# A change to a kernel

A Trainium2 kernel in raw Bass. Each change is traced through the code before it is run; then its result is given, and at the end why.

## The inputs

From the reference program:

~~~python
D_MODEL = 1024
BATCH = 1
SEQ = 1024
DEPTH = 1
MIX_W = D_MODEL
M_HEADS = 4
M_HEAD_DIM = MIX_W // (2 * M_HEADS)
M_W = M_HEADS * M_HEAD_DIM
M_CHUNK = 128
CONV_K = 5
N_GATE = 4 * M_HEADS
A_HEADS = 4
A_V_DIM = (MIX_W - M_W) // A_HEADS
A_NOPE = A_V_DIM
A_ROPE = A_NOPE // 2
A_W = A_HEADS * A_V_DIM
Q_LORA = 3 * D_MODEL // 8
KV_LORA = D_MODEL // 4
ROPE_BASE = 10000.0
Q_BLOCK = 128
N_GROUPS = 4
EXP_PER_GROUP = 8
N_EXPERTS = N_GROUPS * EXP_PER_GROUP
TOP_K = 2
D_EXPERT = D_MODEL // 2
MOE_BLOCK = 128
POS_OFFSET_MAX = 1024
LN_EPS = 1e-5
RMS_EPS = 1e-6
IN_SIZES = (M_W, M_W, M_W, M_W, N_GATE, Q_LORA, KV_LORA, A_ROPE)
N_IN = 4 * M_W + N_GATE + Q_LORA + KV_LORA + A_ROPE
kernel_name = 'hymba_mlstm_mla_hmoe_deepnorm_encoder'
_drawn_inputs = setup_inputs
def setup_inputs(seed: int = 0) -> dict:
    key = jax.random.key(seed)
    ks = iter(jax.random.split(key, 48))
    f32 = jnp.float32
    L, D = DEPTH, D_MODEL
    beta = (8.0 * DEPTH) ** -0.25
    def nrm(shape, scale):
        return scale * jax.random.normal(next(ks), shape, f32)
    x = nrm((BATCH, SEQ, D), 1.0)
    c = nrm((BATCH, D), 1.0)
    positions = (jnp.arange(SEQ, dtype=jnp.int32)[None, :]
                 + jax.random.randint(next(ks), (BATCH, 1), 0, POS_OFFSET_MAX, dtype=jnp.int32))
    fb = jnp.linspace(3.0, 6.0, M_HEADS, dtype=f32)
    zb = jnp.zeros((M_HEADS,), f32)
    gate_base = jnp.stack([zb, fb, zb, fb])
    return {
        'x': x,
        'c': c,
        'positions': positions,
        'w_ada': nrm((L, D, 6 * D), 0.5 * D ** -0.5),
        'b_ada': nrm((L, 6 * D), 0.02),
        'w_in': nrm((L, D, N_IN), D ** -0.5),
        'conv_w': nrm((L, CONV_K, 2 * M_W), CONV_K ** -0.5),
        'conv_b': nrm((L, 2 * M_W), 0.02),
        'gate_b': gate_base[None] + nrm((L, 4, M_HEADS), 0.1),
        'mh_norm_g': 1.0 + nrm((L, M_W), 0.02),
        'q_norm_g': 1.0 + nrm((L, Q_LORA), 0.02),
        'kv_norm_g': 1.0 + nrm((L, KV_LORA), 0.02),
        'w_uq': nrm((L, Q_LORA, A_HEADS * (A_NOPE + A_ROPE)), Q_LORA ** -0.5),
        'w_ukv': nrm((L, KV_LORA, A_HEADS * (A_NOPE + A_V_DIM)), KV_LORA ** -0.5),
        'attn_norm_g': 1.0 + nrm((L, A_W), 0.02),
        'w_out': nrm((L, MIX_W, D), beta * MIX_W ** -0.5),
        'ln1_g': 1.0 + nrm((L, D), 0.02),
        'ln1_b': nrm((L, D), 0.02),
        'w_rg': nrm((L, D, N_GROUPS), D ** -0.5),
        'b_rg': nrm((L, N_GROUPS), 0.01),
        'w_re': nrm((L, D, N_EXPERTS), D ** -0.5),
        'b_re': nrm((L, N_EXPERTS), 0.01),
        'w_gate': nrm((L, N_EXPERTS, D, D_EXPERT), D ** -0.5),
        'w_up': nrm((L, N_EXPERTS, D, D_EXPERT), D ** -0.5),
        'w_down': nrm((L, N_EXPERTS, D_EXPERT, D), beta * D_EXPERT ** -0.5),
        'ln2_g': 1.0 + nrm((L, D), 0.02),
        'ln2_b': nrm((L, D), 0.02),
    }
def setup_inputs(seed=0):
    import zlib
    import numpy as np
    out = dict(_drawn_inputs(seed))
    spreads = {}
    factors = {'conv_b': 8.0,
     'mh_norm_g': 22.0,
     'q_norm_g': 8.0,
     'kv_norm_g': 4.097,
     'attn_norm_g': 14.253,
     'b_rg': 8.0,
     'b_re': 5.828,
     'ln2_g': 7.73,
     'ln2_b': 7.83}
    for name, (base, spread) in spreads.items():
        noise = np.random.default_rng([zlib.crc32(name.encode()), seed]).standard_normal(out[name].shape)
        drawn = base * np.exp(spread * noise) if base else spread * noise
        out[name] = jnp.asarray(drawn.astype(out[name].dtype))
    for name, factor in factors.items():
        out[name] = (out[name] * factor).astype(out[name].dtype)
    return out
~~~

## The kernel

This version passes the check below. Parts that the changes do not touch are left out, as marked.

~~~python
from contextlib import ExitStack, contextmanager
import numpy as np
import concourse.bass as bass
from concourse import mybir
F32 = mybir.dt.float32
I32 = mybir.dt.int32
ALU = mybir.AluOpType
ACT = mybir.ActivationFunctionType
AX = mybir.AxisListType.X
P = 128
D = 1024
T = 1024
TT = T // P
KD = D // P
H = 4
HD = 128
QL, KVL, RO = 384, 256, 64
# ... lines 18 to 25 left out
ASCALE = (HD + RO) ** -0.5
BIG = 1e30
EARLY = 2 * D // 512
# ... lines 29 to 36 left out
PC = 256
# ... lines 38 to 67 left out
        self.eng, self.sem, self.n, self.off = eng, sem, 0, 0
    def link(self, ins):
        ins.then_inc(self.sem, 1)
        self.n += 1
        self.eng.wait_ge(self.sem, self.off + self.n if self.n else self.off)
# ... lines 73 to 88 left out
class Kernel:
    def __init__(self, nc, ins, out):
        self.nc, self.i, self.out = nc, ins, out
        self.ctx = ExitStack()
        self.live = []
        self.scratch_dram()
    def sb(self, name, shape, dt=F32, ctx=None):
        return (ctx or self.ctx).enter_context(self.nc.sbuf_tensor(name, shape, dt))
    def sem(self, name):
        self.live.append(self.nc.alloc_semaphore(name=name))
        return self.live[-1]
# ... lines 100 to 113 left out
            self.ps = self.ctx.enter_context(nc.psum_tensor("ps", [P, 8, 512], F32))
# ... lines 115 to 153 left out
    def c(self, at, n=P, parts=P):
        return self.cst[0:parts, at:at + n]
    def keep_clocked(self, bank, n):
        for _ in range(n):
            self.nc.tensor.matmul(self.ps[:, bank, :], self.c(C_ID), self.cst[:, 0:512], start=True, stop=True)
    def project_tokens(self):
        nc, ps, cst, mod = self.nc, self.ps, self.cst, self.mod
# ... lines 161 to 170 left out
        s_v, s_one, s_zr = self.sem("proj_dve"), self.sem("ones_col"), self.sem("zero_row_ready")
# ... lines 172 to 182 left out
        with ExitStack() as x, nc.Block() as block:
# ... lines 184 to 195 left out
            ident = self.c(C_ID)
            SH, SC = 0, 1
# ... lines 198 to 222 left out
            def _(dve):
                ch = Chain(dve, s_v)
                def normed(t):
# ... lines 226 to 236 left out
                    nc.vector.tensor_scalar(xn[:, j], xs[:, j], mv[:, 0:1], ve[:, 1:2], ALU.subtract, ALU.mult).then_inc(s_xn, 1)
                    dve.wait_ge(s_xn, t + 1)
                def turned(t):
                    dve.wait_ge(s_tr, t + 1)
                    nc.vector.tensor_copy(self.uT[:, 4:KD, t * P:(t + 1) * P], ps[:, 2 * t + 1, :].rearrange("p (k t) -> p k t", k=4)).then_inc(s_ud, 1)
# ... lines 242 to 255 left out
                def values(t, n, bank):
                    dve.wait_ge(s_g[0], n)
                    nc.vector.tensor_copy(self.vaug[:, t, :, 0:HD], ps[:, bank, :].rearrange("p (h d) -> p h d", h=H)).then_inc(s_e[0], 1)
# ... lines 259 to 291 left out
            def _(act):
# ... lines 293 to 298 left out
                def partial(i):
# ... lines 300 to 303 left out
                    nc.scalar.copy(part[:, i % 2, 0:n], ps[:, 7, 0:n]).then_inc(s_part, 1)
                def std(t):
                    act.wait_ge(s_var, t + 1)
                    nc.scalar.activation(ve[:, 1:2], ve[:, 0:1], ACT.Sqrt).then_inc(s_std, 1)
                def turned(t):
                    act.wait_ge(s_tr, t + 1)
                    nc.scalar.copy(self.uT[:, 0:4, t * P:(t + 1) * P], ps[:, 2 * t, :].rearrange("p (k t) -> p k t", k=4)).then_inc(s_ua, 1)
                def modulated(t):
                    act.wait_ge(s_tr, t + 1)
                    for k in range(4):
                        op = nc.scalar.activation(self.uT[:, k, t * P:(t + 1) * P], ps[:, 0, k * P:(k + 1) * P], ACT.Identity,
                                                  bias=modc[:, SH, k:k + 1], scale=modc[:, SC, k:k + 1])
# ... lines 316 to 319 left out
                def latents(t):
                    act.wait_ge(s_g[3], t + 1)
                    nc.scalar.copy(self.ckv[:, t, :], ps[:, 5, 0:256])
                    nc.scalar.copy(self.kr[:, t, :], ps[:, 5, 256:320]).then_inc(s_e[3], 1)
                def first_latents(t):
                    at = first_at[t][3][1]
                    nc.scalar.copy(self.ckv[:, t, CKV2:KVL], ps[:, 5, at:at + KVL - CKV2])
                    nc.scalar.copy(self.kr[:, t, :], ps[:, 5, at + KVL - CKV2:at + 208]).then_inc(s_e[3], 1)
# ... lines 328 to 354 left out
            def _(pe):
# ... lines 356 to 370 left out
                def turn(t, bank):
                    pe.wait_ge(s_xn, t + 1)
                    for k in range(KD):
                        mm = nc.tensor.transpose(ps[:, bank + k // 4, (k % 4) * P:(k % 4 + 1) * P], xn[:, t % 2, k * P:(k + 1) * P], ident)
                    mm.then_inc(s_tr, 1)
# ... lines 376 to 432 left out
    def project_channels(self, up):
        nc, ps = self.nc, self.ps
# ... lines 435 to 439 left out
        s_cw, s_v, s_pad = self.sem("conv_w_loaded"), self.sem("conv_dve"), self.sem("conv_pad")
# ... lines 441 to 461 left out
        with ExitStack() as x, nc.Block() as block:
# ... lines 463 to 487 left out
            ang, kk, tmp = rest[:, 0], rest[:, 1:3], rest[:, 3]
# ... lines 489 to 492 left out
            def _(sp):
# ... lines 494 to 525 left out
                for d in range(2):
                    at = d * (TT - 1) * P
                    sp.dma_start(self.mb0[:, d], self.md[d][:, at:at + P].partition_broadcast(P)).then_inc(self.s_mb[d][0], 16)
# ... lines 529 to 536 left out
            def _(pe):
                m_ = nc.tensor
# ... lines 539 to 560 left out
                m_.transpose(ps[0:64, 5, 0:P], ahc[:].rearrange("p d h c -> p (d h c)"), self.c(C_ID)).then_inc(s_at, 1)
# ... lines 562 to 564 left out
                m_.transpose(ps[:, 6, 0:64], mT[:], self.cst[0:64, C_ID:C_ID + 64]).then_inc(s_mc, 1)
# ... lines 566 to 573 left out
            def _(act):
# ... lines 575 to 578 left out
                a.activation(flat(nf[:]), flat(nf[:]), ACT.Exp).then_inc(s_e, 1)
                act.wait_ge(s_e, 1)
                a.activation(flat(nf[:]), flat(nf[:]), ACT.Ln, bias=1.0).then_inc(s_l, 1)
# ... lines 582 to 586 left out
                for c in range(7):
# ... lines 588 to 591 left out
                    a.copy(raw[:, j, 2:T + 2], ps[:, 2 * j:2 * j + 2, :].rearrange("p a b -> p (a b)")).then_inc(s_raw[j], 1)
# ... lines 593 to 596 left out
                a.copy(raw[:, 1, 2:T // 2 + 2], ps[:, 2, :]).then_inc(s_lraw, 1)
                act.wait_ge(s_mb, 1)
                a.activation(flat(self.emm[:]), flat(mcol[:, 0]), ACT.Exp, scale=-1.0).then_inc(s_fin, 1)
                act.wait_ge(s_f, 1)
                a.activation(flat(self.wg[:]), flat(self.wg[:]), ACT.Exp).then_inc(s_fin, 1)
                a.activation(flat(self.dec[:]), flat(self.dec[:]), ACT.Exp).then_inc(s_fin, 1)
                act.wait_ge(s_lmm, 2)
                a.copy(raw[:, 1, T // 2 + 2:T + 2], ps[:, 3, :]).then_inc(s_lraw, 1)
# ... lines 605 to 608 left out
            def _(dve):
# ... lines 610 to 612 left out
                v.memset(raw[:, :, T + 2:T + 4], 0.0).then_inc(s_pad, 1)
# ... lines 614 to 634 left out
                v.scalar_tensor_tensor(out=flat(lf[:]), in0=f, scalar=0.0, in1=flat(nf[:]), op0=ALU.min, op1=ALU.subtract).then_inc(s_lf, 1)
# ... lines 636 to 643 left out
                x1, x2, sn, cs = self.kr[:, :, 0:32], self.kr[:, :, 32:64], self.tab[:, 0], self.tab[:, 1]
# ... lines 645 to 682 left out
                def turned():
                    dve.wait_ge(s_at, 1)
                    v.tensor_copy(aT[:, 0:P], ps[0:64, 5, 0:P]).then_inc(s_atc, 1)
                    v.tensor_copy(aT[:, P:P + 1], ps[0:64, 5, P:P + 1]).then_inc(s_atc, 1)
# ... lines 687 to 695 left out
                def factors():
# ... lines 697 to 701 left out
                    for d in range(2):
                        ch.link(v.tensor_tensor(self.wg[:, d], self.acol[:, d], mend[:, d, 1], ALU.subtract))
                        op = v.tensor_tensor(self.dec[:, d], self.mext[:, d, 1:TT + 1, :], mend[:, d, 1], ALU.subtract)
# ... lines 705 to 711 left out
                turned()
# ... lines 713 to 721 left out
    def mlstm(self, up):
        nc, ps = self.nc, self.ps
        N = ("mm", "w", "a", "sc", "kt", "p", "kw", "q", "o", "cm", "h", "cn")
        S = {n: [self.sem(f"ml_{n}{d}") for d in range(2)] for n in N}
        s_mb = self.s_mb
        s_v, s_c0 = self.sem("ml_dve"), self.sem("ml_state0")
# ... lines 728 to 738 left out
        with ExitStack() as x, nc.Block() as block:
            sb = lambda n, s: self.sb(n, s, ctx=x)
            mb1, w, ab, p, q, kw = (sb(n, [P, 2, H, P]) for n in ("m_spread_odd", "W", "ab", "pT", "qs", "kw"))
# ... lines 742 to 751 left out
            cols = lambda i, d: slice(chunk(i, d) * P, (chunk(i, d) + 1) * P)
            @block.sync
            def _(sp):
                def modulation(n):
                    if n > 1:
                        sp.wait_ge(s_lp, n - 1)
                    at = EARLY * 512 + n * PC
                    sp.dma_start(w_late[n % 2], w_ada[:, :, at:at + PC]).then_inc(s_lw[n % 2], 16)
# ... lines 760 to 764 left out
                def bias(r):
                    at = EARLY * 512 + r * D
                    sp.dma_start(late_rows[r], self.i["b_ada"][at:at + D].partition_broadcast(P)).then_inc(s_lb[r], 16)
                maxima(*HALVES[2])
                maxima(*HALVES[3])
                bias(0)
# ... lines 771 to 773 left out
                for k in range(len(HALVES) - 2):
# ... lines 775 to 777 left out
                    if k % 4 == 1 and k // 4 < 3:
                        bias(k // 4 + 1)
# ... lines 780 to 785 left out
            def _(act):
                a = nc.scalar
                def decays(i, d):
# ... lines 789 to 792 left out
                    for h in range(H):
                        op = a.activation(ab[:, d, h, :], mb[i % 2][:, d, h, :], ACT.Exp, bias=self.mext[:, d, c + 1, h:h + 1], scale=-1.0)
                    op.then_inc(S["a"][d], 1)
                    act.wait_ge(S["mm"][d], i + 1)
                    for h in range(H):
                        op = a.activation(w[:, d, h, :], w[:, d, h, :], ACT.Exp, bias=self.acol[:, d, c, h:h + 1], scale=-1.0)
# ... lines 799 to 808 left out
                def kept(i, d):
# ... lines 810 to 812 left out
                    a.copy(self.hdir[:, 1 - d, chunk(i, d), :], ps[:, d, :]).then_inc(s_keep[d], 1)
# ... lines 814 to 819 left out
                for k in range(len(HALVES)):
# ... lines 821 to 825 left out
                    a.copy(part[:], ps[:, 7, 0:PC]).then_inc(s_lpc, 1)
# ... lines 827 to 830 left out
                    if k == len(HALVES) - 4:
                        a.copy(tn[:, QL + KVL:].rearrange("p (a b c) -> p a b c", a=1, b=2), self.kr2[:, 0:1]).then_inc(s_kr, 1)
# ... lines 833 to 839 left out
            def _(pe):
                t = nc.tensor
                def scores(i, d):
                    if i >= TT // 2:
                        return
                    if i > 0:
                        pe.wait_ge(S["p"][d], i)
                        pe.wait_ge(s_keep[d], i)
                    for h in range(H):
                        m = t.matmul(ps[:, d, h * P:(h + 1) * P], self.qkT[:, 4 + h, cols(i, d)], self.qkT[:, h, cols(i, d)], start=True, stop=True)
                    m.then_inc(S["sc"][d], 1)
# ... lines 851 to 906 left out
                scores(0, 0)
                key_turns(0, 0)
                scores(0, 1)
# ... lines 910 to 912 left out
                for k, (i, d) in enumerate(HALVES):
# ... lines 914 to 919 left out
                    if k + 2 < len(HALVES):
                        scores(*HALVES[k + 2])
# ... lines 922 to 924 left out
            def _(dve):
                v = nc.vector
                ch = Chain(dve, s_v)
# ... lines 928 to 989 left out
                                        ALU.mult).then_inc(s_n, 1)
                    rows(i, d)
                    state(i, d)
                    if k + 2 < len(HALVES):
                        weighted(*HALVES[k + 2])
# ... lines 995 to 1000 stand in the diff
        nc, ps = self.nc, self.ps
        s_w, s_wkv, s_gg, s_v = self.sem("w_uq_loaded"), self.s_wkv, self.s_gg, self.sem("lat_dve")
        s_n, s_kr, s_tr, s_cT = self.s_lat
        s_tre = self.sem("krT_copied")
        s_qn, s_kn, s_qr, s_va = (self.sem(n) for n in ("qn_product", "kn_product", "qr_product", "va_product"))
        s_qne, s_kne, s_qrot, s_vae, s_qrt, s_qrte = (self.sem(n) for n in ("qn_copied", "kn_copied", "qr_rotated", "va_copied", "qr_transposed", "qrT_copied"))
        self.qnT = self.sb("qnT", [P, TT + 1, H, P], ctx=at)
        self.qrT = self.sb("qrT", [P, TT + 1, 2, P], ctx=at)
        self.knT = self.sb("knT", [P, H, T], ctx=at)
        self.krT = self.sb("krT", [P, T], ctx=at)
        self.va = self.sb("va", [P, TT, H * HD], ctx=at)
        s_cen, s_sq, s_var, s_std = (self.sem(n) for n in ("mln_centred", "mln_squared", "mln_var", "mln_std"))
        NL = QL // P + KVL // P
        with ExitStack() as x, nc.Block() as block:
            wq = self.sb("w_uq", [P, QL // P, H * (HD + RO)], ctx=x)[:]
            wkv = self.wkv
            sq = self.sb("mln_sq", [P, H, HD], ctx=x)[:]
            sm = self.sb("mln_sum", [P, 2, H], ctx=x)
            by_head = lambda ap: ap.rearrange("p (h e) -> p h e", h=H)
# ... lines 1020 to 1028 stand in the diff
                sp.dma_start(wq, self.i["w_uq"].rearrange("(k p) n -> p k n", p=P)).then_inc(s_w, 16)
            @block.gpsimd
            def _(pool):
                nc.gpsimd.memset(self.qnT[:, TT:TT + 1], 0.0)
                nc.gpsimd.memset(self.qrT[:, TT:TT + 1], 0.0)
            @block.vector
            def _(dve):
                v = nc.vector
                ch = Chain(dve, s_v)
                for s in (s_kne, s_qrot):
                    dve.sem_inc(s, 1)
                def norm(t):
                    dve.wait_ge(s_tr, t)
                    ch.link(v.tensor_tensor(tn[:, 0:QL].unsqueeze(1), self.cq[:, bass.ds(t, 1), :],
                                            self.rlat[:, 0, bass.ds(t, 1)].unsqueeze(2).to_broadcast([P, 1, QL]), ALU.mult))
                    v.tensor_tensor(tn[:, QL:QL + KVL].unsqueeze(1), self.ckv[:, bass.ds(t, 1), :],
                                    self.rlat[:, 1, bass.ds(t, 1)].unsqueeze(2).to_broadcast([P, 1, KVL]), ALU.mult).then_inc(s_n, 1)
                def rotate(t):
# ... lines 1047 to 1063 stand in the diff
                    ch.link(v.tensor_scalar_mul(sm[:, 0], sm[:, 0], 1.0 / HD))
                    v.tensor_tensor(hf(t), hf(t), bc(sm[:, 0]), ALU.subtract).then_inc(s_cen, 1)
                    dve.wait_ge(s_cen, t + 1)
                def variance(t):
                    dve.wait_ge(s_sq, t + 1)
                    ch.link(v.tensor_reduce(sm[:, 1], sq, AX, ALU.add))
# ... lines 1070 to 1078 left out
                for t in range(TT):
                    if t > 0 and t + 1 < TT:
                        norm(t + 1)
                    gated(t)
                    if t + 1 < TT:
                        centred(t + 1)
# ... lines 1085 to 1090 stand in the diff
                for s in (s_qne, s_vae, s_tre, s_qrte):
                    act.sem_inc(s, 1)
                def key_tile(t):
                    act.wait_ge(s_tr, t)
                    a.copy(tn[:, QL + KVL:].rearrange("p (a b c) -> p a b c", a=1, b=2), self.kr2[:, bass.ds(t, 1)]).then_inc(s_kr, 1)
                def turned(t, j):
                    act.wait_ge(s_tr, t + 1)
                    for l in range(NL):
                        op = a.mul(cT[j][:, l, :], ps[:, l // 4, (l % 4) * P:(l % 4 + 1) * P], gg[:, l:l + 1])
# ... lines 1100 to 1111 stand in the diff
                        act.wait_ge(s_var, t)
                    a.activation(sq, hf(t), ACT.Square).then_inc(s_sq, 1)
                def std(t):
                    act.wait_ge(s_var, t + 1)
                    a.activation(sm[:, 1], sm[:, 1], ACT.Sqrt).then_inc(s_std, 1)
                a.copy(self.krT[:, 0:P], ps[:, NL // 4, (NL % 4) * P:(NL % 4 + 1) * P]).then_inc(s_tre, 1)
# ... lines 1118 to 1132 stand in the diff
                ident = self.c(C_ID)
                pe.sem_inc(s_qrt, 1)
                nq = QL // P
                def turn(t):
                    pe.wait_ge(s_n, t + 1)
                    pe.wait_ge(s_kr, t + 1)
                    pe.wait_ge(s_tre, t + 1)
                    for j in range(NL + 1):
                        m = m_.transpose(ps[:, j // 4, (j % 4) * P:(j % 4 + 1) * P], tn[:, j * P:(j + 1) * P], ident)
                    m.then_inc(s_tr, 1)
                def products1(t, j):
                    pe.wait_ge(s_cT, t + 1)
                    pe.wait_ge(s_wkv, 16)
                    pe.wait_ge(s_kne, t + 1)
                    for h in range(H):
                        for k in range(KVL // P):
                            m = m_.matmul(ps[:, 3, h * P:(h + 1) * P], wkv[:, k, h * 256:h * 256 + P], cT[j][:, nq + k, :],
                                          start=k == 0, stop=k == KVL // P - 1)
                    m.then_inc(s_kn, 1)
                    pe.wait_ge(s_vae, t + 1)
                    for k in range(KVL // P):
                        m = m_.matmul(ps[:, 5, :], cT[j][:, nq + k, :], wkv[:, k, :].rearrange("p (h e) -> p h e", h=H)[:, :, HD:],
                                      start=k == 0, stop=k == KVL // P - 1)
                    m.then_inc(s_va, 1)
                    pe.wait_ge(s_w, 16)
                    pe.wait_ge(s_qrot, t + 1)
                    for k in range(nq):
                        m = m_.matmul(ps[:, 4, 0:H * RO], cT[j][:, k, :], wq[:, k, :].rearrange("p (h e) -> p h e", h=H)[:, :, HD:],
# ... lines 1161 to 1195 stand in the diff
                sp.dma_start(self.wo[:], self.i["w_out"].rearrange("(k p) n -> p k n", p=P)).then_inc(self.s_wo, 16)
# ... lines 1197 to 1213 stand in the diff
                    m.then_inc(s_t, 1)
                def out(n, h):
                    j = h % 2
                    pe.wait_ge(s_oe, n + 1)
# ... lines 1218 to 1226 stand in the diff
                        pe.wait_ge(s_p, n + 1)
                        turn(0)
# ... lines 1229 to 1235 stand in the diff
                        out(n, 2 * g)
                        pe.wait_ge(s_ta, n + 2)
                        out(n + 1, 2 * g + 1)
# ... lines 1239 to 1250 stand in the diff
                        a.copy(pT[:, 0, 4:8, :], ps[:, 5, :].rearrange("p (k t) -> p k t", k=4)).then_inc(s_ta, 1)
                    else:
                        a.copy(pT[:, 1].rearrange("p k t -> p (k t)"), ps[:, 4:6, :].rearrange("p a b -> p (a b)")).then_inc(s_ta, 1)
# ... lines 1254 to 1275 stand in the diff
                def out(n, t, h):
                    j = h % 2
# ... lines 1278 to 1286 stand in the diff
                        n = t * H + 2 * g
                        turned(n)
                        dve.wait_ge(s_oe, n + 2)
# ... lines 1290 to 1297 stand in the diff
    def output_projection(self):
        nc, ps, mod = self.nc, self.ps, self.mod
        s_x, s_w, s_ag, s_row, s_v, s_osq, s_oms, s_ostd, s_oan = (self.sem(n) for n in (
            "x_all_loaded", "w_router_loaded", "attn_g_loaded", "ln1_rows_loaded", "op_dve", "oa_squared", "oa_var", "oa_std", "oa_normed"))
        s_ht, s_hT, s_y, s_ye = (self.sem(n) for n in ("h_half_turned", "hT_half_ready", "y_half_product", "y_half_read"))
# ... lines 1303 to 1307 left out
        with ExitStack() as x, nc.Block() as block:
            sb = lambda n, s: self.sb(n, s, ctx=x)
            x1 = sb("x1", [P, TT, D])
# ... lines 1311 to 1326 left out
            def _(sp):
                sp.dma_start(ag[:], self.i["attn_norm_g"].partition_broadcast(P)).then_inc(s_ag, 16)
                sp.dma_start(x1[:], self.i["x"].rearrange("(t p) d -> p t d", p=P)).then_inc(s_x, 16)
# ... lines 1330 to 1336 left out
                for t in range(TT):
                    sp.wait_ge(s_x1, t + 1)
                    sp.dma_start(x1_t[t], x1[:, t, :]).then_inc(s_x1st, 16)
# ... lines 1340 to 1346 left out
            def _(act):
                a = nc.scalar
                def squared(t):
                    if t > 0:
                        act.wait_ge(s_osq, t)
                    a.activation(sqh[:], self.oa[:, t, :], ACT.Square, accum_out=ro[:, t:t + 1]).then_inc(s_osq, 1)
                def turned(t):
                    for half in range(2):
                        act.wait_ge(s_ht, 2 * t + half + 1)
                        if t > 1:
                            act.wait_ge(s_y, 2 * (t - 1))
                        a.copy(hT[:, t % 2, 4 * half:4 * half + 4, :].rearrange("p k t -> p (k t)"), ps[:, half, :]).then_inc(s_hT, 1)
# ... lines 1359 to 1364 left out
                def u2_turned(t):
                    for half in range(2):
# ... lines 1367 to 1369 left out
                        a.copy(uT[:, 4 * half:4 * half + 4].rearrange("p k t -> p (k t)"), ps[:, 4 + half, :]).then_inc(s_uT, 1)
                def logits(t):
                    act.wait_ge(s_l, t + 1)
                    a.copy(self.lg[:, t, :], ps[:, 6, 0:NG + E]).then_inc(s_le, 1)
                squared(0)
                act.wait_ge(s_oms, 1)
                a.activation(ro[:, 0:1], ro[:, 0:1], ACT.Sqrt).then_inc(s_ostd, 1)
                turned(0)
                for t in range(1, TT):
                    squared(t)
                act.wait_ge(s_oms, 2)
                a.activation(ro[:, 1:TT], ro[:, 1:TT], ACT.Sqrt).then_inc(s_ostd, 1)
                for t in range(TT):
                    if t + 1 < TT:
                        turned(t + 1)
# ... lines 1385 to 1394 left out
            def _(pe):
                m_ = nc.tensor
                ident = self.c(C_ID)
                def turn(t):
                    for half, rows in enumerate((self.hm, self.oa)):
                        if half:
                            if t == 0:
                                self.keep_clocked(7, 4)
                            pe.wait_ge(s_oan, t + 1)
                        if t > 0:
                            pe.wait_ge(s_hT, 2 * (t - 1) + half + 1)
                        for k in range(4):
                            m = m_.transpose(ps[:, half, k * P:(k + 1) * P], rows[:, t, k * P:(k + 1) * P], ident)
                        m.then_inc(s_ht, 1)
                def products(t, half):
                    if t > 0:
                        pe.wait_ge(s_ye, 2 * (t - 1) + half + 1)
                    for k in range(KD):
                        if half == 0 and k % 4 == 0:
                            pe.wait_ge(s_hT, 2 * t + k // 4 + 1)
                        m = m_.matmul(ps[:, 2 + half, :], hT[:, t % 2, k, :], wo[:, k, half * 512:half * 512 + 512], start=k == 0, stop=k == KD - 1)
                    m.then_inc(s_y, 1)
                def u2_turn(t):
                    for half in range(2):
# ... lines 1419 to 1421 left out
                        for k in range(4 * half, 4 * half + 4):
                            m = m_.transpose(ps[:, 4 + half, (k % 4) * P:(k % 4 + 1) * P], u2[:, t % 2, k * P:(k + 1) * P], ident)
                        m.then_inc(s_ut, 1)
                def logits(t):
# ... lines 1426 to 1429 left out
                    for k in range(KD):
                        if k % 4 == 0:
                            pe.wait_ge(s_uT, 2 * t + k // 4 + 1)
                        m = m_.matmul(ps[:, 6, 0:NG + E], uT[:, k, :], wr[:, k, :], start=k == 0, stop=k == KD - 1)
                    m.then_inc(s_l, 1)
                turn(0)
                pe.wait_ge(self.s_wo, 16)
                for t in range(TT):
                    products(t, 0)
                    if t + 1 < TT:
                        turn(t + 1)
# ... lines 1441 to 1446 left out
                self.keep_clocked(7, 8)
# ... lines 1448 to 1450 left out
            def _(dve):
                v = nc.vector
                ch = Chain(dve, s_v)
# ... lines 1454 to 1469 left out
                def gained(src, gain):
                    ch.link(v.scalar_tensor_tensor(out=z[:], in0=src, scalar=mv[:, 0:1], in1=gain, op0=ALU.subtract, op1=ALU.mult))
# ... lines 1472 to 1474 left out
                for t in range(TT):
                    for half in range(2):
                        cs = slice(half * 512, half * 512 + 512)
                        dve.wait_ge(s_y, 2 * t + half + 1)
                        v.tensor_tensor(z[:, cs], ps[:, 2 + half, :], mod[:, 2, cs], ALU.mult).then_inc(s_ye, 1)
                        dve.wait_ge(s_ye, 2 * t + half + 1)
                        ch.link(v.scalar_tensor_tensor(out=z[:, cs], in0=x1[:, t, cs], scalar=ALPHA, in1=z[:, cs], op0=ALU.mult, op1=ALU.add))
                        ch.link(v.bn_stats(st[:, half, :], z[:, cs]))
# ... lines 1483 to 1486 left out
                    v.scalar_tensor_tensor(out=x1[:, t, :], in0=z[:], scalar=ve[:, 0, 1:2], in1=b1[:], op0=ALU.mult, op1=ALU.add).then_inc(s_x1, 1)
                    dve.wait_ge(s_x1, t + 1)
                    for half in range(2):
                        ch.link(v.bn_stats(st[:, half, :], x1[:, t, half * 512:half * 512 + 512]))
                    factors(1, s_v2, s_s2, t)
                    gained(x1[:, t, :], mod[:, 4, :])
# ... lines 1493 to 1495 left out
                    for half in range(2):
                        ks = slice(4 * half, 4 * half + 4)
# ... lines 1498 to 1500 left out
    def experts(self):
        nc, ps, ctx = self.nc, self.ps, self.ctx
        s_v, s_d, s_e, s_d2, s_e2, s_A, s_rank, s_cols, s_rows, s_tbl = (self.sem(n) for n in (
# ... lines 1504 to 1523 left out
        s_cv, s_var, s_std, s_o, s_st = (self.sem(n) for n in ("cb_dve", "varC", "stdC", "out_ready", "out_stored"))
# ... lines 1525 to 1527 left out
        with ExitStack() as x, nc.Block() as block:
# ... lines 1529 to 1572 left out
            x1 = wg[:].rearrange("p a k f -> p (a k f)").rearrange("p (t d) -> p t d", t=TT)
# ... lines 1574 to 1580 left out
            entry = lambda eng, row, b, hi: eng.value_load(tbl[0:1, row, bass.ds(b, 1)], min_val=0, max_val=hi)
            @block.sync
            def _(sp):
# ... lines 1584 to 1587 left out
                for j, (src, dst) in enumerate(((wg_d, wg), (wu_d, wu), (wd_d, wd))):
                    sp.dma_start(dst[:, 1], src[bass.ds(first, 1)].rearrange("a p k f -> p (a k) f")).then_inc(s_w[j], 16)
                sp.wait_ge(s_tbl, 7)
                n = count(sp)
                with turns(sp, n) as b:
# ... lines 1593 to 1595 left out
                    sp.dma_start(lwg[:], wg_d[bass.ds(le, 1)].rearrange("a p k f -> p (a k) f")).then_inc(s_lgu, 16)
                    sp.dma_start(lwu[:], wu_d[bass.ds(le, 1)].rearrange("a p k f -> p (a k) f")).then_inc(s_lgu, 16)
                    sp.wait_ge(s_lY, b + 1)
                    sp.dma_start(lwd[:], wd_d[bass.ds(le, 1)].rearrange("a p k f -> p (a k) f")).then_inc(s_ld, 16)
                    new = entry(sp, 3, b, 1)
                    with sp.If(new > 0):
# ... lines 1602 to 1604 left out
                        for j, (src, dst) in enumerate(((wg_d, wg), (wu_d, wu), (wd_d, wd))):
# ... lines 1606 to 1608 left out
                            sp.dma_start(dst[:, bass.ds(buf, 1)].rearrange("p a k f -> p (a k) f"),
                                         src[bass.ds(e, 1)].rearrange("a p k f -> p (a k) f")).then_inc(s_w[j], 16)
                sp.wait_ge(s_G, n + 1)
                for t in range(TT):
                    sp.dma_start(x1[:, t], self.x1d[t * P:(t + 1) * P, :]).then_inc(s_x1[t], 16)
# ... lines 1614 to 1617 left out
                for t in range(TT):
                    sp.wait_ge(s_o, t + 1)
# ... lines 1620 to 1670 left out
            def _(pe):
                m_ = nc.tensor
                ident = self.c(C_ID)
                def turn():
                    for k in range(KD):
                        m = m_.transpose(ps[:, k // 4, (k % 4) * P:(k % 4 + 1) * P], xg[:, k * P:(k + 1) * P], ident)
                    m.then_inc(s_xt, 1)
# ... lines 1678 to 1684 left out
                m_.matmul(ps[:, 1, 0:TT * E], self.c(C_ONE), Af, start=True, stop=True).then_inc(s_rank, 1)
# ... lines 1686 to 1797 left out
            def _(act):
                a = nc.scalar
                ident = self.c(C_ID)
                a.mul(al[:], ident, ALPHA).then_inc(s_al, 1)
                act.wait_ge(s_d, 1)
                a.activation(gx[:, 1], gx[:, 1], ACT.Exp).then_inc(s_e, 1)
                act.wait_ge(s_d2, 1)
                a.activation(eg[:], eg[:], ACT.Exp).then_inc(s_e2, 1)
# ... lines 1806 to 1809 left out
                a.copy(xT[:].rearrange("p k t -> p (k t)"), ps[:, 0:2, :].rearrange("p a b -> p (a b)")).then_inc(s_xT, 1)
                act.wait_ge(s_lxt, 1)
                a.copy(xlT[:].rearrange("p k t -> p (k t)"), ps[:, 7, 0:KD * LC]).then_inc(s_lxT, 1)
                with turns(act, n) as b:
# ... lines 1814 to 1817 left out
                    a.copy(xT[:].rearrange("p k t -> p (k t)"), ps[:, 0:2, :].rearrange("p a b -> p (a b)")).then_inc(s_xT, 1)
# ... lines 1819 to 1822 left out
                    a.copy(xlT[:].rearrange("p k t -> p (k t)"), ps[:, 0, 0:KD * LC]).then_inc(s_lxT, 1)
                def diagonals(t):
                    if t > 1:
                        act.wait_ge(s_sum, t - 1)
                    for k in range(2):
                        a.mul(dg[:, t % 2, k, :], ident, self.wts[:, k, t:t + 1]).then_inc(s_dg, 1)
# ... lines 1829 to 1835 left out
            def _(dve):
# ... lines 1837 to 1849 left out
                v.tensor_tensor(gx[:, 1], g4, b3(gm[:], NG), ALU.subtract).then_inc(s_d, 1)
# ... lines 1851 to 1862 left out
                v.tensor_tensor(eg[:], mk[:, 1], mk[:, 0], ALU.subtract).then_inc(s_d2, 1)
# ... lines 1864 to 1938 left out
                for at, j in ((0, 0), (6, 1), (1, 2), (3, 3), (2, 4)):
                    v.tensor_copy(tbl[:, at], row(j)).then_inc(s_tbl, 1)
# ... lines 1941 to 1969 left out
                for t in range(TT):
# ... lines 1971 to 1977 left out
                    v.scalar_tensor_tensor(out=z[:, t], in0=rows, scalar=mv[:, 0:1], in1=self.g2[:], op0=ALU.subtract, op1=ALU.mult).then_inc(s_read, 1)
# ... lines 1979 to 1981 left out
                    v.scalar_tensor_tensor(out=z[:, t], in0=z[:, t], scalar=ve[:, j, 1:2], in1=self.b2[:], op0=ALU.mult, op1=ALU.add).then_inc(s_o, 1)
# ... lines 1983 to 1999 left out
~~~

## The check

Each version is built for the chip and then run in the instruction-level simulator with its race detector on. The run must end, and the outputs must be finite and agree with the reference within bounds. A version can fail by a data race, a semaphore race, a deadlock, NaN or inf, wrong values, a read of memory that it has not written, or a refusal by the build. The simulator fills memory that was never written with NaN and refuses most reads of bytes that still belong to an earlier tile.

## Change 1, to the kernel above

~~~diff
--- before.py
+++ after.py
@@ -995,6 +995,10 @@
                 modulated(len(HALVES) - 1)
     def attention(self):
         with ExitStack() as at:
+            self.qs, self.qrs = self.sb("qs_tile", [P, H, P], ctx=at), self.sb("qrs_tile", [P, 2, P], ctx=at)
+            self.pb = self.sb("probs", [P, 2, T], ctx=at)
+            self.mx, self.nm, self.rs = (self.sb(n, [P, 2], ctx=at) for n in ("mx", "nm", "rs"))
+            self.s_q, self.s_S, self.s_nm, self.s_p = (self.sem(n) for n in ("q_tile", "pair_scores", "neg_max", "probs"))
             self.latent_projections(at)
             self.attend()
     def latent_projections(self, at):
@@ -1020,9 +1024,12 @@
             hf, hb, hm = (lambda t: by_head(self.hdir[:, 0, t, :])), (lambda t: by_head(self.hdir[:, 1, t, :])), (lambda t: by_head(self.hm[:, t, :]))
             bc = lambda ap: ap.unsqueeze(2).to_broadcast([P, H, HD])
             gg = self.lat_g
+            qn_bank = lambda t: {TT - 2: 7, TT - 1: 5}.get(t, 2)
+            qr_bank = lambda t: 4 if t == TT - 1 else 6
             tn = self.lat_tile
             cT = [self.latT0, self.sb("latT_odd", [P, NL, P], ctx=x)]
-            qr = self.sb("qr_tile", [P, H, RO], ctx=x)
+            qr = self.sb("qr_tile", [P, 2, H, RO], ctx=x)
+            qr_of = lambda t: qr[:, t % 2]
             tmp = self.sb("qr_tmp", [P, H, 32], ctx=x)
             @block.sync
             def _(sp):
@@ -1047,17 +1054,18 @@
                     dve.wait_ge(s_kn, t + 1)
                     v.tensor_copy(self.knT[:, :, bass.ds(t * P, P)], ps[:, 3, :].rearrange("p (h t) -> p h t", h=H)).then_inc(s_kne, 1)
                     dve.wait_ge(s_qr, t + 1)
-                    dve.wait_ge(s_qrt, t + 1)
+                    if t > 1:
+                        dve.wait_ge(s_qrt, t)
                     pq = ps[:, 4, 0:H * RO].rearrange("p (h e) -> p h e", h=H)
                     x1, x2 = pq[:, :, 0:32], pq[:, :, 32:64]
                     sn = self.tab[:, 0, bass.ds(t, 1), :].to_broadcast([P, H, 32])
                     cs = self.tab[:, 1, bass.ds(t, 1), :].to_broadcast([P, H, 32])
-                    ch.link(v.tensor_tensor(qr[:, :, 0:32], x1, cs, ALU.mult))
+                    ch.link(v.tensor_tensor(qr_of(t)[:, :, 0:32], x1, cs, ALU.mult))
                     ch.link(v.tensor_tensor(tmp[:], x2, sn, ALU.mult))
-                    ch.link(v.tensor_tensor(qr[:, :, 0:32], qr[:, :, 0:32], tmp[:], ALU.subtract))
-                    ch.link(v.tensor_tensor(qr[:, :, 32:64], x2, cs, ALU.mult))
+                    ch.link(v.tensor_tensor(qr_of(t)[:, :, 0:32], qr_of(t)[:, :, 0:32], tmp[:], ALU.subtract))
+                    ch.link(v.tensor_tensor(qr_of(t)[:, :, 32:64], x2, cs, ALU.mult))
                     ch.link(v.tensor_tensor(tmp[:], x1, sn, ALU.mult))
-                    v.tensor_tensor(qr[:, :, 32:64], qr[:, :, 32:64], tmp[:], ALU.add).then_inc(s_qrot, 1)
+                    v.tensor_tensor(qr_of(t)[:, :, 32:64], qr_of(t)[:, :, 32:64], tmp[:], ALU.add).then_inc(s_qrot, 1)
                 def centred(t):
                     ch.link(v.tensor_tensor(hf(t), hf(t), hb(t), ALU.add))
                     ch.link(v.tensor_reduce(sm[:, 0], hf(t), AX, ALU.add))
@@ -1085,6 +1093,9 @@
                     rotate(t)
                     if t + 1 < TT:
                         variance(t + 1)
+                dve.wait_ge(self.s_S, 1)
+                self.maximum(ch, 0)
+                self.maximum(ch, 1)
             @block.scalar
             def _(act):
                 a = nc.scalar
@@ -1100,12 +1111,16 @@
                     op.then_inc(s_cT, 1)
                     a.copy(self.krT[:, bass.ds(t * P, P)], ps[:, NL // 4, (NL % 4) * P:(NL % 4 + 1) * P]).then_inc(s_tre, 1)
                 def copies(t):
+                    values(t)
+                    queries(t)
+                def values(t):
                     act.wait_ge(s_va, t + 1)
                     a.copy(self.va[:, bass.ds(t, 1), :], ps[:, 5, :].rearrange("p (a n) -> p a n", a=1)).then_inc(s_vae, 1)
+                def queries(t):
                     act.wait_ge(s_qn, t + 1)
-                    a.copy(self.qnT[:, bass.ds(t, 1)], ps[:, 2, :].rearrange("p (a h t) -> p a h t", a=1, h=H)).then_inc(s_qne, 1)
+                    a.copy(self.qnT[:, bass.ds(t, 1)], ps[:, qn_bank(t), :].rearrange("p (a h t) -> p a h t", a=1, h=H)).then_inc(s_qne, 1)
                     act.wait_ge(s_qrt, t + 2)
-                    a.copy(self.qrT[:, bass.ds(t, 1)], ps[:, 6, 0:2 * P].rearrange("p (a b t) -> p a b t", a=1, b=2)).then_inc(s_qrte, 1)
+                    a.copy(self.qrT[:, bass.ds(t, 1)], ps[:, qr_bank(t), 0:2 * P].rearrange("p (a b t) -> p a b t", a=1, b=2)).then_inc(s_qrte, 1)
                 def squared(t):
                     act.wait_ge(s_cen, t + 1)
                     if t > 0:
@@ -1118,15 +1133,26 @@
                 key_tile(1)
                 squared(0)
                 std(0)
-                for t in range(TT):
-                    if t + 1 < TT:
-                        if t > 0:
-                            key_tile(t + 1)
-                        turned(t + 1, (t + 1) % 2)
-                        squared(t + 1)
-                    copies(t)
-                    if t + 1 < TT:
-                        std(t + 1)
+                for t in range(TT - 1):
+                    if t > 0:
+                        key_tile(t + 1)
+                    turned(t + 1, (t + 1) % 2)
+                    squared(t + 1)
+                    if t < TT - 2:
+                        copies(t)
+                    else:
+                        values(t)
+                    std(t + 1)
+                    if t == 0:
+                        act.wait_ge(s_qne, 2)
+                        act.wait_ge(s_qrte, 2)
+                        a.copy(self.qs[:], self.qnT[:, 0])
+                        a.copy(self.qrs[:], self.qrT[:, 0]).then_inc(self.s_q, 1)
+                values(TT - 1)
+                self.exponent(act, 0, 0)
+                self.exponent(act, 1, 1)
+                queries(TT - 2)
+                queries(TT - 1)
             @block.tensor
             def _(pe):
                 m_ = nc.tensor
@@ -1161,35 +1187,62 @@
                                       start=k == 0, stop=k == nq - 1)
                     m.then_inc(s_qr, 1)
                 def products2(t, j):
-                    pe.wait_ge(s_qne, t + 1)
+                    if t < TT - 1:
+                        pe.wait_ge(s_qne, t + 1)
+                    else:
+                        pe.wait_ge(s_vae, TT + 1)
                     for h in range(H):
                         for k in range(nq):
-                            m = m_.matmul(ps[:, 2, h * P:(h + 1) * P], wq[:, k, h * 192:h * 192 + P], cT[j][:, k, :],
+                            m = m_.matmul(ps[:, qn_bank(t), h * P:(h + 1) * P], wq[:, k, h * 192:h * 192 + P], cT[j][:, k, :],
                                           start=k == 0, stop=k == nq - 1)
                     m.then_inc(s_qn, 1)
                     pe.wait_ge(s_qrot, t + 2)
-                    pe.wait_ge(s_qrte, t + 1)
+                    pe.wait_ge(s_qrte, t + 1 if t < TT - 1 else t)
                     for pair in range(2):
-                        m = m_.transpose(ps[:, 6, pair * P:(pair + 1) * P], qr[:, 2 * pair:2 * pair + 2, :].rearrange("p h e -> p (h e)"), ident)
+                        m = m_.transpose(ps[:, qr_bank(t), pair * P:(pair + 1) * P], qr_of(t)[:, 2 * pair:2 * pair + 2, :].rearrange("p h e -> p (h e)"), ident)
                     m.then_inc(s_qrt, 1)
-                for t in range(TT):
+                for t in range(TT - 2):
                     products1(t, t % 2)
-                    if t + 1 < TT:
-                        turn(t + 1)
+                    turn(t + 1)
                     products2(t, t % 2)
+                products1(TT - 2, 0)
+                turn(TT - 1)
+                products1(TT - 1, 1)
+                pe.wait_ge(s_kne, TT + 1)
+                pe.wait_ge(s_tre, TT)
+                pe.wait_ge(s_qne, TT - 1)
+                pe.wait_ge(self.s_q, 1)
+                self.pair_scores(0)
+                products2(TT - 2, 0)
+                products2(TT - 1, 1)
                 self.keep_clocked(7, 1)
+    def pair_scores(self, g):
+        ps, m_ = self.ps, self.nc.tensor
+        for j in range(2):
+            for half in range(2):
+                sl = slice(half * 512, half * 512 + 512)
+                m_.matmul(ps[:, 2 * j + half, :], self.qs[:, 2 * g + j, :], self.knT[:, 2 * g + j, sl], start=True, stop=False)
+        for half in range(2):
+            sl = slice(half * 512, half * 512 + 512)
+            for j in range(2):
+                lo = RO * j
+                m = m_.matmul(ps[:, 2 * j + half, :], self.qrs[lo:lo + RO, g, :], self.krT[lo:lo + RO, sl], start=False, stop=True)
+        m.then_inc(self.s_S, 1)
+    def maximum(self, ch, j):
+        v = self.nc.vector
+        ch.link(v.tensor_reduce(self.mx[:, j:j + 1], self.ps[:, 2 * j:2 * j + 2, :].rearrange("p a b -> p (a b)"), AX, ALU.max))
+        v.tensor_scalar_mul(self.nm[:, j:j + 1], self.mx[:, j:j + 1], -ASCALE).then_inc(self.s_nm, 1)
+    def exponent(self, act, n, j):
+        act.wait_ge(self.s_nm, n + 1)
+        self.nc.scalar.activation(self.pb[:, j, :], self.ps[:, 2 * j:2 * j + 2, :].rearrange("p a b -> p (a b)"), ACT.Exp,
+                                  bias=self.nm[:, j:j + 1], scale=ASCALE, accum_out=self.rs[:, j:j + 1]).then_inc(self.s_p, 1)
     def attend(self):
         nc, ps = self.nc, self.ps
-        s_q, s_S, s_nm, s_p, s_t, s_td, s_ta, s_o, s_oe, s_v = (self.sem(n) for n in (
-            "q_tile", "pair_scores", "neg_max", "probs", "probs_turned", "pT_dve", "pT_act", "attn_out", "attn_copied", "att_dve"))
+        s_q, s_S, s_nm, s_p = self.s_q, self.s_S, self.s_nm, self.s_p
+        s_t, s_td, s_ta, s_o, s_oe, s_v = (self.sem(n) for n in ("probs_turned", "pT_dve", "pT_act", "attn_out", "attn_copied", "att_dve"))
         with ExitStack() as x, nc.Block() as block:
-            qs = self.sb("qs_tile", [P, H, P], ctx=x)
-            qrs = self.sb("qrs_tile", [P, 2, P], ctx=x)
-            pb = self.sb("probs", [P, 2, T], ctx=x)
+            qs, qrs, pb, nm, rs = self.qs, self.qrs, self.pb, self.nm, self.rs
             pT = self.sb("probsT", [P, 2, TT, P], ctx=x)
-            mx = self.sb("mx", [P, 2], ctx=x)
-            nm = self.sb("nm", [P, 2], ctx=x)
-            rs = self.sb("rs", [P, 2], ctx=x)
             ri = self.sb("ri", [P, 2], ctx=x)
             @block.sync
             def _(sp):
@@ -1197,17 +1250,6 @@
             @block.tensor
             def _(pe):
                 m_ = nc.tensor
-                def scores(g):
-                    for j in range(2):
-                        for half in range(2):
-                            sl = slice(half * 512, half * 512 + 512)
-                            m_.matmul(ps[:, 2 * j + half, :], qs[:, 2 * g + j, :], self.knT[:, 2 * g + j, sl], start=True, stop=False)
-                    for half in range(2):
-                        sl = slice(half * 512, half * 512 + 512)
-                        for j in range(2):
-                            lo = RO * j
-                            m = m_.matmul(ps[:, 2 * j + half, :], qrs[lo:lo + RO, g, :], self.krT[lo:lo + RO, sl], start=False, stop=True)
-                    m.then_inc(s_S, 1)
                 def turn(j):
                     for k in range(TT):
                         m = m_.transpose(ps[:, 4 + k // 4, (k % 4) * P:(k % 4 + 1) * P], pb[:, j, k * P:(k + 1) * P], self.c(C_ID))
@@ -1218,9 +1260,6 @@
                     for k in range(TT):
                         m = m_.matmul(ps[:, 6 + j, 0:HD], pT[:, j, k, :], self.va[:, k, h * HD:(h + 1) * HD], start=k == 0, stop=k == TT - 1)
                     m.then_inc(s_o, 1)
-                pe.wait_ge(s_q, 1)
-                scores(0)
-                self.keep_clocked(6, 2)
                 with pe.Fori(0, TT) as t:
                     for g in range(2):
                         n = t * H + 2 * g
@@ -1229,7 +1268,7 @@
                         if g == 1:
                             pe.wait_ge(s_q, t + 2)
                         pe.wait_ge(s_p, n + 2)
-                        scores(1 - g)
+                        self.pair_scores(1 - g)
                         pe.wait_ge(s_td, t * 2 + g + 1)
                         pe.wait_ge(s_ta, n + 1)
                         turn(1)
@@ -1239,12 +1278,6 @@
             @block.scalar
             def _(act):
                 a = nc.scalar
-                a.copy(qs[:], self.qnT[:, 0])
-                a.copy(qrs[:], self.qrT[:, 0]).then_inc(s_q, 1)
-                def exponent(n, j):
-                    act.wait_ge(s_nm, n + 1)
-                    a.activation(pb[:, j, :], ps[:, 2 * j:2 * j + 2, :].rearrange("p a b -> p (a b)"), ACT.Exp,
-                                 bias=nm[:, j:j + 1], scale=ASCALE, accum_out=rs[:, j:j + 1]).then_inc(s_p, 1)
                 def turned(n, j):
                     act.wait_ge(s_t, n + 1)
                     if j == 0:
@@ -1254,22 +1287,19 @@
                 with act.Fori(0, TT) as t:
                     for g in range(2):
                         n = t * H + 2 * g
-                        exponent(n, 0)
-                        exponent(n + 1, 1)
                         turned(n, 0)
                         if g == 0:
                             act.wait_ge(s_S, t * 2 + 2)
                             a.copy(qs[:], self.qnT[:, bass.ds(t + 1, 1)].rearrange("p a h t -> p (a h) t"))
                             a.copy(qrs[:], self.qrT[:, bass.ds(t + 1, 1)].rearrange("p a h t -> p (a h) t")).then_inc(s_q, 1)
                         turned(n + 1, 1)
+                        self.exponent(act, n + 2, 0)
+                        self.exponent(act, n + 3, 1)
             @block.vector
             def _(dve):
                 v = nc.vector
                 ch = Chain(dve, s_v)
                 dve.sem_inc(s_oe, 2)
-                def maximum(j):
-                    ch.link(v.tensor_reduce(mx[:, j:j + 1], ps[:, 2 * j:2 * j + 2, :].rearrange("p a b -> p (a b)"), AX, ALU.max))
-                    v.tensor_scalar_mul(nm[:, j:j + 1], mx[:, j:j + 1], -ASCALE).then_inc(s_nm, 1)
                 def turned(n):
                     dve.wait_ge(s_t, n + 1)
                     v.tensor_copy(pT[:, 0, 0:4, :], ps[:, 4, :].rearrange("p (k t) -> p k t", k=4)).then_inc(s_td, 1)
@@ -1278,9 +1308,6 @@
                     dve.wait_ge(s_o, n + 1)
                     v.tensor_scalar(self.oa[:, bass.ds(t, 1), h * HD:(h + 1) * HD], ps[:, 6 + j, 0:HD].unsqueeze(1), ri[:, j:j + 1], None,
                                     ALU.mult).then_inc(s_oe, 1)
-                dve.wait_ge(s_S, 1)
-                maximum(0)
-                maximum(1)
                 with dve.Fori(0, TT) as t:
                     ch.enter(t, 3 * 2)
                     for g in range(2):
@@ -1290,8 +1317,8 @@
                         dve.wait_ge(s_p, n + 2)
                         ch.link(v.reciprocal(ri[:], rs[:]))
                         dve.wait_ge(s_S, t * 2 + g + 2)
-                        maximum(0)
-                        maximum(1)
+                        self.maximum(ch, 0)
+                        self.maximum(ch, 1)
                         out(n, t, 2 * g)
                         out(n + 1, t, 2 * g + 1)
                     ch.leave(TT)
~~~

### Trace

1. Hunks in order.
   - `attention`: `qs`, `qrs`, `pb`, `mx`, `nm`, `rs` and semaphores `s_q`, `s_S`, `s_nm`, `s_p` move ahead of `latent_projections`.
   - Latent setup: `qn_bank` is 7 for t=6, 5 for t=7, else 2. `qr_bank` is 4 for t=7, else 6. `qr` becomes two slots.
   - `rotate`: waits `s_qrt` at t only for t>1, and uses `qr_of(t)`.
   - Vector end: waits `s_S` 1, then two `maximum`.
   - Scalar: `copies` splits into `values` and `queries`. The last two `queries` come after two `exponent` calls. `qs` and `qrs` are copied at t=0.
   - Tensor: the last two tiles are reordered, with `pair_scores(0)` in banks 0 to 3 before `products2(6)` and `products2(7)`.
   - New methods `pair_scores`, `maximum`, `exponent`; `attend` loses its prologue and rotates `exponent` to the end of each half trip.

2. Space. The latent phase grows by 2 KiB (`qs`), 1 KiB (`qrs`), 8 KiB (`pb`), 1 KiB (second `qr` slot) and a few small columns per partition. The other live tensors are partly in left-out lines, so no total can be formed.

3. `qr` slots. `s_qrt` starts at 1 by `pe.sem_inc(s_qrt, 1)`, and `products2(t)` raises it to t+2. `rotate(2)` waits 2, so `products2(0)` has finished with slot 0. `rotate(6)` waits 6 (`products2(4)`), `rotate(7)` waits 7 (`products2(5)`). Each is the previous user of the same slot. The transposes wait `s_qrot` at t+2, which `rotate(t)` supplies on top of the initial 1.

4. `qs`. On the scalar engine at t=0, `copies(0)` raises `s_qne` and `s_qrte` from 1 to 2, and the copy waits for 2 on both. `qnT[:, 0]` and `qrT[:, 0]` are therefore written before they are read. The tensor engine waits `s_q` 1 before using the copies.

5. Is `pair_scores(0)` safe on banks 0 to 3? Bank 2 was last read by `queries(5)`, which makes `s_qne` 1+6=7; `pe.wait_ge(s_qne, TT - 1)` asks for 7. Bank 3 and all of `knT`: `s_kne` is 1+8=9, and the wait asks `TT + 1`=9.
   Banks 0 and 1 and `krT`: `s_tre` gets 1 initially, 1 for tile 0 and 7 from `turned(1..7)`, ending at 9. The wait asks only `TT`=8, which `turned(6)` meets. Is the tile 7 copy of `krT` uncovered?

6. `products1(7)` earlier waits `s_vae` at 8. That value comes from `values(6)`, issued by the scalar engine in its trip t=6 after `turned(7, 1)` and `squared(7)`. The Trainium skill (PSUM page) states that ScalarE's queue is strict FIFO, so `values(6)` finishing follows the copy in `turned(7)`. The count of 8 looks short, but `pe.wait_ge(s_vae, t + 1)` covers the access.

7. Does the tail deadlock? `products1(6)` needs `s_cT` 7, `s_kne` 7, `s_vae` 7 and `s_qrot` 7, all from tiles 5 and 6. `turn(7)` needs `norm(7)` and `key_tile(7)`. `values(6)` needs `s_va` 7, from `products1(6)`. `products1(7)` needs `s_cT` 8, `s_vae` 8, `s_kne` 8 and `s_qrot` 8, where `rotate(6)` waits only on `products1(6)` and `s_qrt` 6. `rotate(7)` needs `products1(7)` and `s_qrt` 7. Then `s_kne` 9 lets the scores run, `s_S` becomes 1, the two `maximum` raise `s_nm` to 2, and the scalar engine runs both exponents. `queries(6)` waits `s_qn` 7 from `products2(6)`, whose waits (`s_qne` 7, `s_qrot` 8, `s_qrte` 7) do not depend on it. `gated` lies partly in left-out lines, but `std(7)` precedes it without needing the deferred queries. No cycle appears in the printed lines.

8. Bank reuse for the deferred queries. `products2(6)` writes query products to bank 7 and transposes to bank 6; `s_qrte` 7 means `queries(5)` has emptied bank 6. `products2(7)` writes bank 5 after `s_vae` 9, so `values(7)` has read it. It writes bank 4 after `s_qrot` 9, so `rotate(7)` has read it; `s_qrte` at 7 is enough since bank 4 is not bank 6.

9. What follows these on the tensor queue? The untouched line `self.keep_clocked(7, 1)`. Its body is `matmul(self.ps[:, bank, :], self.c(C_ID), self.cst[:, 0:512], start=True, stop=True)`, so it overwrites all 512 columns of bank 7. Before this change the latent tensor code used banks 0 to 6, and bank 7 was free. Now `qn_bank(6)` is 7, and that bank holds live data.

10. Is the dummy matmul ordered after the read? The reader is `queries(TT - 2)`: `act.wait_ge(s_qn, t + 1)` with 7, then `a.copy(self.qnT[:, ...], ps[:, qn_bank(t), :]...)`, which raises `s_qne` to 8. A tensor wait for `s_qne` 8 or `s_qrte` 8 would order it. After `products2(6)` the tensor engine waits only on `s_vae` 9, `s_qrot` 9 and `s_qrte` at t=7. The first comes from `values(7)`, ahead of the exponents. The second comes from `rotate(7)`. The third was met by `queries(5)`. None follows `queries(6)`, and `keep_clocked` waits for nothing.
    The scalar engine meanwhile has two 1024-column exponents, themselves waiting for the maxima, before it reaches `queries(6)`. The overwrite is likely to land before or during the copy. The same access also risks the bank collision that the Trainium skill's PSUM page describes between a TensorE write and a ScalarE read. If the overwrite lands first, the queries of tile 6 are replaced by constants.

11. Remaining places in `attend`. `s_nm` gets 2 + 2·16 = 34 increments, and the last exponents (n=32, 33) ask for 33 and 34. `exponent(n + 2, 0)` rewrites `pb[:, 0]` after `turned(n, 0)` waited `s_t` n+1, and `pb[:, 1]` follows `s_t` n+2. `rs` is read by the reciprocal before the maxima that release the exponents. Chain links per trip remain 3·2, matching `ch.enter(t, 3 * 2)`; the chain now enters with no earlier links, and `enter` is left out. Extra scores and exponents after the last tile use the zeroed tile `TT`, as `memset(self.qnT[:, TT:TT + 1], 0.0)` provides. Operands of the new calls match the moved ones.

12. Weighing. Step 10 gives a write and a read of bank 7 on two engines with no ordering on any schedule, before `attend` begins. The race detector should report it; wrong values would be a consequence. Unknown space is the only competing earlier failure. The forecast is a data race on PSUM bank 7 between `keep_clocked(7, 1)` and the copy in `queries(6)`.

Verdict before the run: it fails with a data race (chance of passing: 4 in 100).

### Result

The version failed with a data race.

~~~text
PsumBankConflict: PSUM bank conflict (core 0): PE WRITE(ps) and the earlier Activation READ(ps) both use PSUM bank 7, partitions 0-31, and nothing orders them: the earlier instruction is Activation instruction #401 and engine PE is only synchronized with Activation instructions through #398.
Prior Instruction I-3282 : ACT TensorCopy wait:S[qn_product]>=7 out=[dt.float32@qnT_set+3072:[[4608, 128], [1, 512]]] in=[dt.float32@ps_set+3584:[[4096, 128], [1, 512]]]  update:S[qn_copied]++1
Current Instruction I-3655 :  PE Matmult out=[dt.float32@ps_set+3584:[[4096, 128], [1, 512]]] in=[dt.float32@cst_set:[[1985, 128], [1, 512]], dt.float32@cst_set:[[1985, 128], [1, 128]]] start_tensor_calc=True stop_tensor_calc=True tile_size=(128, 128) tile_position=(0, 0) 
~~~

## Trying a fix

Step 10 found this fault. I-3655 is the PE dummy matmul of `keep_clocked(7, 1)`; I-3282, Activation #401, is the bank 7 copy in `queries(TT - 2)`. PE is synchronized only through #398. The repair needs `s_qne` at 8 first, since all eight banks are live there.

~~~diff
--- before.py
+++ after.py
@@ -1216,4 +1216,5 @@
                 products2(TT - 2, 0)
                 products2(TT - 1, 1)
+                pe.wait_ge(s_qne, TT)
                 self.keep_clocked(7, 1)
     def pair_scores(self, g):
~~~

`s_qne` starts at 1, and the copies of tiles 0 to 6 bring it to 8, so the wait orders the dummy write after the bank 7 read. No cycle arises: `queries(6)` needs only products and transposes issued before this wait. The increment of `queries(7)` follows the counted ones on the same engine. The remaining risk is a fault in `attend` that the race hid, such as `ch.enter` with no earlier links, whose body is left out. Chance of passing: 87 in 100.

The patched version passed the check.

The run confirms that the added wait orders the dummy write after tile 6's copy, in the simulator; the patched version was not run on a chip. It cures the fault with no more order than that pair needs, and keeps the dummy matmul. It gives up any overlap of that matmul with the exponents. The forecast's "needs only products and transposes" is false: both exponents precede `queries(6)` and wait for the Vector engine's maxima. The body of `enter` is left out, so the try could not check it; the pass alone speaks for it.

## Why change 1 failed

The deciding rule, from the message and the Trainium skill's PSUM page, is that accesses by two engines to one bank and quadrant need an order between them. Before the change the query product used bank 2 for every tile, and nothing read the dummy product in bank 7. A chip could be harmed too, depending on timing: an overlap raises an error and mostly corrupts the read, and a matmul landing first replaces tile 6's queries.

The trace in hindsight. The forecast was right. Steps 9 and 10 decided it: bank 7 became live, and no tensor wait follows `queries(6)`. Recounted, `s_vae`, `s_qrot` and `s_qrte` stand at 9, 9 and 7 in the last waits, as written. Step 6 rests the tile 7 `krT` copy on the strict FIFO queue; `values(6)` does follow that copy there, and the patched version passes with no report on the pair. Step 7's absence of a cycle rests partly on left-out `gated` lines, and step 11 leaves `enter` open. The patched version passes, which settles space, and the simulator's view of deadlock and those orderings, not the chip's.

Step 10's guess that the overwrite would likely land before or during the copy is not borne out in the simulated run: the message names the Activation read as the earlier access, and the fault is that nothing orders the two. Step 9's "banks 0 to 6" leaves out the dummy matmul itself, which already wrote bank 7.

To carry over. When a change gives live data to a PSUM bank that was free, look for every access that the old code still makes to that bank, a filler matmul for one, and check that it is ordered, before or after, against each new access by another engine.
